# A change to a kernel

A Trainium2 kernel in raw Bass. Each change is traced through the code before it is run; then its result is given, and at the end why.

## The inputs

From the reference program:

~~~python
D_MODEL = 1024
BATCH = 1
SEQ = 256
DEPTH = 1
CHUNK = 64
Q_BLOCK = 128
RMS_EPS = 1e-6
ROPE_THETA = 10000.0
MAX_STREAM_OFFSET_CHUNKS = 512
DA_HEADS = 8
DA_HEAD_DIM = 64
DA_QK_WIDTH = DA_HEADS * 2 * DA_HEAD_DIM
DA_V_DIM = 2 * DA_HEAD_DIM
DA_V_WIDTH = DA_HEADS * DA_V_DIM
MLA_HEADS = 8
MLA_Q_RANK = 384
MLA_KV_RANK = 256
MLA_NOPE_DIM = 128
MLA_ROPE_DIM = 64
MLA_V_DIM = 128
MLA_QK_DIM = MLA_NOPE_DIM + MLA_ROPE_DIM
MLA_V_WIDTH = MLA_HEADS * MLA_V_DIM
IN_SPLITS = (DA_QK_WIDTH, DA_QK_WIDTH, DA_V_WIDTH, MLA_Q_RANK, MLA_KV_RANK, MLA_ROPE_DIM,
             D_MODEL, D_MODEL)
IN_COLS = sum(IN_SPLITS)
D_FF = ((8 * D_MODEL // 3 + 255) // 256) * 256
RET_HEADS = 8
RET_QK_DIM = 64
RET_V_DIM = 128
DSA_HEADS = 8
DSA_HEAD_DIM = 64
DSA_KV_LATENT = 128
IDX_HEADS = 8
IDX_DIM = 64
IDX_TOPK = 256
N_BUCKETS = 32
MAX_DISTANCE = 128
N_GROUPS = 4
EXPERTS_PER_GROUP = 4
N_EXPERTS = N_GROUPS * EXPERTS_PER_GROUP
EXPERT_FF = 256
EXPERT_TOPK = 2
MOE_BLOCK = 4096
def setup_inputs(seed=0):
    out = dict(first_inputs(seed))
    for name, value in second_inputs(seed + 1).items():
        if name != "x":
            out[name + "_2"] = value
    return out
def setup_inputs(seed=0):
    import zlib
    import numpy as np
    out = dict(_drawn_inputs(seed))
    spreads = {}
    factors = {'q_a_norm': 6.802,
     'kv_a_norm': 4.676,
     'b_ada_2': 8.0,
     'norm_mix_g_2': 5.597,
     'ret_gn_g_2': 8.0,
     'dsa_kv_norm_g_2': 8.0,
     'rel_bias_2': 6.849,
     'b_gate_2': 8.0,
     'norm_ffn_g_2': 5.275,
     'b_group_router_2': 8.0,
     'b_expert_router_2': 8.0}
    for name, (base, spread) in spreads.items():
        noise = np.random.default_rng([zlib.crc32(name.encode()), seed]).standard_normal(out[name].shape)
        drawn = base * np.exp(spread * noise) if base else spread * noise
        out[name] = __import__('jax').numpy.asarray(drawn.astype(out[name].dtype))
    for name, factor in factors.items():
        out[name] = (out[name] * factor).astype(out[name].dtype)
    return out
~~~

## The kernel

This version passes the check below. Parts that the changes do not touch are left out, as marked.

~~~python
from contextlib import ExitStack
import numpy as np
import concourse.bass as bass
from concourse import mybir
F32 = mybir.dt.float32
F32R = mybir.dt.float32r
I32 = mybir.dt.int32
ALU = mybir.AluOpType
ACT = mybir.ActivationFunctionType
AX = mybir.AxisListType
P = 128
D = 1024
S = 256
NT = S // P
# ... lines 15 to 17 left out
W = 512
# ... lines 19 to 24 left out
EPS = 1e-6
# ... lines 26 to 28 left out
QR, KVR, ROPE, NOPE = 384, 256, 64, 128
MLA_QK = NOPE + ROPE
# ... lines 31 to 33 left out
EW = 256
N_FFN = DFF // EW
N_EXP = 16
# ... lines 37 to 45 left out
TWO_PI_PARTS = (6.28125, 0.0019350051879882812, 3.01991598819e-07)
ROUND = 12582912.0
SM_DA, SM_CQ, SM_CKV, SM_LT, SM_B, SM_END = 0, 128, 512, 768, 896, 916
JOBS = [("x1", D, EPS, 2, 2), ("cq", QR, EPS, 2, 2), ("ckv", KVR, EPS, 2, 2)]
JOBS += [(f"da{n}", 2 * DA_HD, EPS, 2, 2) for n in range(HEADS)]
JOBS += [("wo.0", D, EPS, 2, 1), ("wo.1", D, EPS, 2, 1), ("x2", D, EPS, 2, 2)]
# ... lines 52 to 58 stand in the diff
IDX_FILL = [1] * 5 + [0] * 3
RET_FILL = [1] * 9
DSA_FILL = [2, 1, 0, 1, 0, 2, 1, 1, 1, 1]
ROTATED_AT = (3, 5)
KEY_ROTATED_AT = (2, 4)
# ... lines 64 to 70 left out
def shape_constants():
    c = np.zeros((P, C_END + X_END), np.float32)
    c[:, C_ID:C_ID + P] = np.eye(P, dtype=np.float32)
    k = np.arange(P)[:, None]
    q = np.arange(S)[None, :]
    d0 = np.abs(q - k).astype(np.float32)
    d0[(k // CHUNK) > (q // CHUNK)] = 1e30
    c[:, C_DIST:C_DIST + S] = d0
    d1 = np.abs(q[:, :P] - k).astype(np.float32)
    d1[(k // CHUNK) > (q[:, :P] // CHUNK)] = 1e30
    c[:, C_DIST + S:C_DIST + SC_W] = d1
    half = np.arange(32, dtype=np.float32)
    f2 = np.power(np.float32(10000.0), -(half * np.float32(2.0)) / np.float32(64)).astype(np.float32)
    for t in range(NT):
        ang = (np.arange(P, dtype=np.float32) + np.float32(t * P))[:, None] * f2[None, :]
        c[:, C_COS2 + 32 * t:C_COS2 + 32 * t + 32] = np.cos(ang.astype(np.float64))
        c[:, C_SIN2 + 32 * t:C_SIN2 + 32 * t + 32] = np.sin(ang.astype(np.float64))
    inv = np.float32(1.0) / np.power(np.float32(10000.0), half * np.float32(2.0 / 64)).astype(np.float32)
    c[:, C_FREQ:C_FREQ + 32] = inv
    c[:, C_W4:C_W4 + 4] = np.arange(4, 0, -1)
    c[:, C_W16:C_W16 + 16] = np.arange(16, 0, -1)
    x = c[:, C_END:]
    x[:, X_BEFORE:X_BEFORE + P] = np.triu(np.ones((P, P), np.float32), 1)
    x[:, X_COUNT:X_COUNT + P] = np.arange(P)
    x[:, X_COEF:X_COEF + 30] = np.array([row for _, row in CHOICES], np.float32).ravel()
    x[:, X_BASE:X_BASE + 10] = [base for base, _ in CHOICES]
    rel = np.arange(REL_W) - (S - 1)
    nb = BUCKETS // 2
    n = np.abs(rel)
# ... lines 100 to 195 left out
AHEAD = 6
# ... lines 197 to 200 left out
def down_unit(p):
    return U_MOE + 4 if p == 0 else N_UNITS - 2 if p == N_EXP - 1 else gate_up_unit(p + 1) + 4
# ... lines 203 to 232 left out
class Counted:
    def __init__(self, engine, done):
        self.engine, self.done, self.n = engine, done, 0
    def __call__(self, instruction):
        self.mark(instruction)
        self.wait()
# ... lines 239 to 241 left out
    def wait(self):
        self.engine.wait_ge(self.done, self.n)
def two_blocks(nc, ins, consts, one_hot_d, small_d, lambda_d, router_d, rel_rows, out):
    ctx = ExitStack()
    with ctx:
        homes = {}
        def sb(name, shape, dt=F32):
# ... lines 249 to 267 left out
        mod = sb("mod", [P, 6 * D])
        rows = sb("rows", [P, 4, D])
# ... lines 270 to 283 left out
        act_junk = idk_t[:, :].bitcast(mybir.dt.bfloat16)
# ... lines 285 to 303 left out
        xn, _ = carve(0, NT, D)
# ... lines 305 to 341 left out
        y_first = [mod[:, 4 * D:5 * D], rows[:, 0, :]]
# ... lines 343 to 367 left out
        y_bank = [[lin[:, 2, :], lin[:, 3, :]], [sco[:, 0, :], sco[:, 1, :]]]
# ... lines 369 to 374 left out
        def st(name, a=0, n=None):
            at, size = cols[name]
            return stat[:, at + a:at + (size if n is None else a + n)]
# ... lines 378 to 390 left out
        def ss(name, a):
            return stat[:, jobs[name][1] + a:jobs[name][1] + a + 1]
        def rstd(name, t):
            if name not in jobs:
                name, t = f"{name}.{t}", 0
            at = jobs[name][1] + jobs[name][4] + t
            return stat[:, at:at + 1]
# ... lines 398 to 400 left out
        used = sem("units_used")
# ... lines 402 to 407 left out
        rows_in = [sem(f"rows{r}_landed") for r in range(3)]
# ... lines 409 to 430 left out
        sq_act = sem("squares_by_act")
# ... lines 432 to 440 left out
        x_ready = sem("residual_updated")
        xn_ready = sem("normalised_rows_ready")
# ... lines 443 to 472 left out
        gates_known = sem("gates_known")
        y_first_done = sem("first_expert_sums_ready")
        y_first_out = sem("first_expert_sums_gated")
# ... lines 476 to 488 left out
        y_done = sem("expert_sums_ready")
# ... lines 490 to 492 left out
        stored = sem("output_stored")
# ... lines 494 to 521 left out
        def _(sp):
            def free_slot(u, shift=0, looped=False):
                if u >= NSLOT or looped:
                    sp.wait_ge(lo_ready, u - NSLOT + 1 + shift)
            def load(name, col=None, shift=0, first=None, looped=False, parts=None):
                weight, c0, width, nk = LOADS[name]
                u = BLOCKS[name][1] if first is None else first
                src = k_tiles(weight)
                for part in range(-(-nk // UK)):
# ... lines 531 to 545 left out
                    sp.dma_start(dst, src[:, part * UK:part * UK + n, where]).then_inc(landed[u % NSLOT], 16)
                    u += 1
            def load_slice(u, e, down, shift=0):
                if not down:
                    for half in range(2):
                        for w in ("w_ffn_gate", "w_ffn_up"):
                            free_slot(u, shift)
                            src = k_tiles(w)[:, 4 * half:4 * half + 4, bass.ds(e * EW, EW)]
# ... lines 554 to 556 left out
                else:
                    for k in range(2):
                        free_slot(u, shift)
                        src = ins["w_ffn_down"][0, bass.ds(e * EW + k * P, P), :]
                        sp.dma_start(raw[:, u % NSLOT, :], src).then_inc(landed[u % NSLOT], 16)
# ... lines 562 to 577 left out
            def free_raw(u):
# ... lines 579 to 581 left out
                if before < U_MOE:
                    sp.wait_ge(lo_ready, before + 1)
                else:
                    sp.wait_ge(used, before + 1)
            def load_gate_up(p, e):
                u = gate_up_unit(p)
                for half in range(2):
                    for w in ("w_exp_gate_2", "w_exp_up_2"):
                        free_raw(u)
                        src = ins[w][0, bass.ds(e, 1)].rearrange("e (k p) n -> p (e k) n", p=P)
                        sp.dma_start(raw_tiles(u)[:, 0, :].rearrange("p (k n) -> p k n", k=4),
                                     src[:, 4 * half:4 * half + 4, :]).then_inc(landed[RAW_AT[u][0]], 16)
                        u += 1
            def load_down(p, e):
                u = down_unit(p)
                for k in range(2):
                    free_raw(u)
                    src = ins["w_exp_down_2"][0, bass.ds(e, 1)].rearrange("e f n -> (e f) n")
                    sp.dma_start(raw_tiles(u)[:, 0, :], src[k * P:(k + 1) * P, :]).then_inc(landed[RAW_AT[u][0]], 16)
                    u += 1
            def load_experts():
                load_gate_up(0, 0)
                sp.wait_ge(evac["dve"], BLOCKS["gt3"][4])
                load_down(0, 0)
                sp.wait_ge(scored, 3 * HEADS)
                sp.wait_ge(used, BLOCKS["xo1"][1])
                sp.wait_ge(xn_ready, 3 * NT)
                sp.wait_ge(bases_ready, 1)
# ... lines 610 to 623 left out
            sp.dma_start(cst[:, 0:P], consts[:, 0:P]).then_inc(ident_in, 16)
            sp.dma_start(x[:, 0, :], ins["x"][0, 0:P, :]).then_inc(x_in[0], 16)
# ... lines 626 to 628 left out
            sp.dma_start(x[:, 1, :], ins["x"][0, P:S, :]).then_inc(x_in[1], 16)
            load("in0", parts=(2, 3))
            load("in1")
            with sp.Fori(1, 2) as i:
                for j in range(2):
                    load("in0", i * (2 * W) + j * W, i * 8, BLOCKS["in0"][1] + 4 * j, True)
            def load_early(n):
                if n == 0:
                    sp.wait_ge(rows_used, 1)
                if n == 1:
                    sp.wait_ge(roped_qk, 1)
                if n >= 3:
                    sp.wait_ge(ada_done, n - 2)
                c = slice(n // DK * D, (n // DK + 1) * D)
                sp.dma_start(early_slots[n % 3], ins["w_ada_2"][0, n % DK * P:(n % DK + 1) * P, c])\
# ... lines 644 to 650 left out
            sp.dma_start(rows[:, 1, :], row_source("ln_mix_post")).then_inc(rows_in[1], 16)
            load("wo0")
            sp.wait_ge(ada_done, 2 * DK)
            sp.dma_start(rows[:, 2, :], row_source("ln_ffn_pre")).then_inc(rows_in[2], 16)
            sp.dma_start(rows[:, 3, :], row_source("ln_ffn_post")).then_inc(rows_in[2], 16)
            load("wo1")
            load_mlp("FFN", N_FFN)
            with sp.Fori(0, 3) as i:
# ... lines 659 to 662 left out
            sp.wait_ge(rows_used, 4)
            gate_src = bass.AP(ins["b_gate_2"].tensor, 0, [[0, P], [1, 2 * D]])
            sp.dma_start(rows[:, 2:4, :].rearrange("p a n -> p (a n)"), gate_src).then_inc(rows_in[2], 16)
            for n in range(4):
                load(f"gt{n}")
            sp.wait_ge(rows_used, 5)
            sp.dma_start(rows[:, 0, :], row_source("norm_ffn_g_2")).then_inc(rows_in[0], 16)
            sp.dma_start(rows[:, 1, :], row_source("norm_final_g_2")).then_inc(rows_in[1], 16)
            for name in ("ro0", "ro1", "do0", "do1", "xo0", "xo1"):
                load(name)
# ... lines 673 to 680 stand in the diff
                return bass.AP(table.tensor, table.offset, [table.ap[0]] + [[0, n] for n in dims] + [[1, 32]])
            n = groups * 64
            by_cos = temp[:, 0, 0:n].rearrange("p (g a n) -> p g a n", g=groups, a=2)
            by_sin = temp[:, 1, 0:n].rearrange("p (g a n) -> p g a n", g=groups, a=2)
            step.mark(engine.tensor_tensor(by_cos, v, over(cos, groups, 2), ALU.mult))
            step.mark(engine.tensor_tensor(by_sin[:, :, 0, :], v[:, :, 1, :], over(nsin, groups), ALU.mult))
            step(engine.tensor_tensor(by_sin[:, :, 1, :], v[:, :, 0, :], over(sin, groups), ALU.mult))
            step(engine.tensor_tensor(v if out is None else out, by_cos, by_sin, ALU.add))
        @block.gpsimd
        def _(pool):
            step = Counted(pool, pool_step)
            step(pool.memset(st("neg_half"), -0.5))
            pool.memset(ones[:, :], 1.0).then_inc(mod_clear, 1)
            def clear_rows(n, c):
                pool.memset(mod[:, c], 0.0).then_inc(mod_clear, 1)
                pool.wait_ge(mod_clear, n)
                pool.dma_start(mod[0:1, c], ins["b_ada_2"][:, c]).then_inc(bias_in, 16)
# ... lines 698 to 715 left out
            def norm_job(name):
# ... lines 717 to 721 left out
                else:
                    pool.wait_ge(sq_act, n_act)
# ... lines 724 to 758 left out
            def ada_early(n):
# ... lines 760 to 767 left out
                pool.tensor_tensor(acc, acc, early_slots[n % 3], ALU.add).then_inc(ada_done, 1)
# ... lines 769 to 778 left out
            pool.dma_start(rows[:, 0, :], row_source("norm_mix_g_2")).then_inc(pool_rows_in[0], 16)
            pool.dma_start(rows[:, 1, :], row_source("ret_gn_g_2")).then_inc(pool_rows_in[1], 16)
# ... lines 781 to 786 left out
            pool.wait_ge(x_ready, 2 * NT)
# ... lines 788 to 808 left out
            for h in range(HEADS):
# ... lines 810 to 813 left out
                pool.tensor_tensor(b[:, P:SC_W], rel_b[h], sel_mask[:, P:SC_W], ALU.add).then_inc(bm_ready, 1)
# ... lines 815 to 819 left out
        def _(act):
            split_at = [0]
            unit_at = [0]
            sq_at = [0]
            def split(u, shift=0, looped=False):
                if u >= U_MOE:
# ... lines 826 to 830 left out
                    if n == 2:
                        act.wait_ge(used, HI_AT[u + 1][1] + 1)
                    act.activation(hi_tiles(u, n), raw_tiles(u, n), ACT.Copy).then_inc(hi_ready, n)
# ... lines 834 to 836 left out
                if u >= NSLOT or looped:
                    act.wait_ge(used, u - NSLOT + 1 + shift)
                act.activation(w_hi[:, s, :], raw[:, s, :], ACT.Copy).then_inc(hi_ready, 1)
            def split_to(n):
                while split_at[0] < min(n, N_UNITS):
                    split(split_at[0])
                    split_at[0] += 1
# ... lines 844 to 854 left out
            def evacuate(name):
                number, u0, units, _, _ = BLOCKS[name]
                act.wait_ge(used, u0 + units)
# ... lines 858 to 872 left out
                for t in range(NT):
                    if kind == "in" and n >= 8:
                        c = (n - 8) * W
                        i = act.activation(gate1[:, t, c:c + W], lin[:, bank + t, :], ACT.Tanh,
                                           scale=st("half_r", t, 1))
                    elif kind == "in" and n < 6:
                        i = act.activation(qkv[:, t, n * W:(n + 1) * W], lin[:, bank + t, :], ACT.Copy,
                                           scale=rstd("x1", t))
# ... lines 881 to 891 left out
            def gate_tanh(name):
# ... lines 893 to 895 left out
                act.activation(g, g, ACT.Tanh, scale=0.5).then_inc(tanh_ready, 1)
            def block_loop(first, pairs, target, scale=lambda t: 1.0, start=None):
                number, u0, units, _, _ = BLOCKS[first]
                assert u0 + LEAD <= split_at[0] <= u0 + 4 and unit_at[0] == u0
                def pair(i, looped):
                    for j in range(2):
# ... lines 902 to 907 left out
                        act.wait_ge(used, i * 8 + (u0 + 4 * j + 4))
                        act.nop()
                        bank = 2 * ((number + j) % 2)
                        for t in range(NT):
                            e = act.activation(target[:, t, bass.ds(i * (2 * W) + j * W, W)],
                                               lin[:, bank + t, :], ACT.Copy, scale=scale(t))
# ... lines 914 to 921 left out
            def turned_hi(name, hi, k0, nk):
                act.wait_ge(turned, TURNS[name][0] + 1)
                src = bank_of(name)[:, 0:nk * S].rearrange("p (k n) -> p k n", k=nk)
                act.activation(hi[:, k0:k0 + nk, :], src, ACT.Copy).then_inc(turn_hi, 1)
            def rows_hi(label, t, scale=1.0):
                for g in (2 * t, 2 * t + 1):
                    act.wait_ge(turned, TURNS[f"{label}.{g}"][0] + 1)
                    act.activation(a_hi[:, 4 * (g % 2):4 * (g % 2) + 4, t * P:(t + 1) * P],
                                   bank_of(f"{label}.{g}").rearrange("p (k n) -> p k n", k=4), ACT.Copy, scale=scale)\
                        .then_inc(turn_hi, 1)
            def turned_copy(name, targets):
                act.wait_ge(turned, TURNS[name][0] + 1)
# ... lines 934 to 948 stand in the diff
                    act.wait_ge(mixed, n - 1)
                for j in range(comps):
                    for t in range(NT):
                        c = slice(0, P) if t == 0 else slice(P, SC_W)
                        k = 4 * (n % 2) + 2 * t + j
                        dst = probs[:, n % 2, j, c]
                        if comps == 2:
                            src = sco[:, j, c]
                        elif n < 2 * HEADS:
                            src = sco[:, n % 2, c]
                        else:
                            src = dst
                        i = act.activation(dst, src, ACT.Exp, bias=st("nmax", k, 1), accum_out=st("rsum", k, 1))
# ... lines 962 to 966 left out
            def gained_hi(g):
                act.wait_ge(turned, TURNS[f"x1.{g}"][0] + 1)
                for k in range(4):
                    kt = 4 * (g % 2) + k
                    i = act.activation(a_hi[:, kt, g // 2 * P:(g // 2 + 1) * P], bank_of(f"x1.{g}")[:, k * P:(k + 1) * P],
                                       ACT.Copy, scale=gain_col[:, kt:kt + 1])
                i.then_inc(turn_hi, 1)
            act.wait_ge(pool_step, 1)
            act.activation(st("route", 30, 1), st("neg_half", 0, 1), ACT.Copy)
# ... lines 976 to 982 left out
            squares("x1", [x[:, t, :] for t in range(NT)])
            gained_hi(2)
            gained_hi(3)
            def start_step(k):
                if k == 3:
                    act.wait_ge(consts_in, 96)
                    act.activation(c_col[:, :], probs[:, 0, 0, 0:DK], ACT.Silu).then_inc(silu_c, 1)
                    act.activation(router_hi[:, :, :], router[:, :, :], ACT.Copy).then_inc(route_hi, 1)
# ... lines 991 to 994 left out
                if k == 4:
                    act.wait_ge(lam_in, 1)
                    act.activation(st("lam", 2, 2), st("lam", 0, 2), ACT.Exp).then_inc(lam_exp, 1)
# ... lines 998 to 1015 left out
            def shift_copied(n0, n1):
                for n in range(n0, n1):
                    act.wait_ge(shift_summed, n + 1)
                    act.activation(mod[:, n * W:(n + 1) * W], sco[:, n % 2, :], ACT.Copy).then_inc(shift_out, 1)
# ... lines 1020 to 1044 left out
            scale = MLA_QK ** -0.5
# ... lines 1046 to 1081 left out
            act.wait_ge(used, u_next)
# ... lines 1083 to 1088 left out
            act.wait_ge(x_ready, NT)
            squares("x2", [x[:, t, :] for t in range(NT)])
            def silu_step(scale, u_end, shift=0):
                act.wait_ge(used, u_end + shift)
                for t in range(NT):
                    act.activation(act_s[:, t, :], lin[:, t, 0:EW], ACT.Silu, scale=scale(t)).then_inc(silud, 1)
# ... lines 1095 to 1131 left out
            act.wait_ge(used, u_next)
            squares("ffn.1", [sco[:, 0:2, :]])
            act.wait_ge(x_ready, NT + 1)
# ... lines 1135 to 1138 left out
            for n in range(2):
                act.wait_ge(early_summed, n + 1)
                act.activation(mod[:, (6 + n) * W:(7 + n) * W], lin[:, n, :], ACT.Copy).then_inc(early_out, 1)
            act.wait_ge(x_ready, NT + 2)
# ... lines 1143 to 1222 left out
            act.wait_ge(used, BLOCKS["xo1"][1])
            split_to(u_next + 2)
            act.wait_ge(x_ready, 2 * NT + 1)
# ... lines 1226 to 1228 left out
            act.wait_ge(x_ready, 2 * NT + 2)
# ... lines 1230 to 1233 left out
            act.wait_ge(xn_ready, 3 * NT)
            for t in range(NT):
                act.activation(xn_hi[:, t, :], xn[:, t, :], ACT.Copy).then_inc(rows_hi_ready, 1)
            def first_silu(t):
                if t == 0:
                    act.wait_ge(first_rows, 6)
                else:
                    act.wait_ge(used, gate_up_unit(0) + 4)
                act.activation(act_s[:, t, :], lin[:, t, 0:EW], ACT.Silu).then_inc(silud, 1)
            def first_turn_hi(t):
                act.wait_ge(turned, TURNS[("moe0", "moe0b")[t]][0] + 1)
                c = slice(t * P, (t + 1) * P)
                act.activation(b_hi[:, 0:2, c], turn[:, 0, :].rearrange("p (k n) -> p k n", k=2)[:, :, c], ACT.Copy)\
                   .then_inc(turn_hi, 1)
            def expert_silu(p):
                act.wait_ge(used, gate_up_unit(p) + 4)
                for t in range(NT if dense(p) else 1):
                    act.activation(act_s[:, t, :], lin[:, t, 0:EW], ACT.Silu).then_inc(silud, 1)
            def expert_hi(p):
                act.wait_ge(turned, TURNS[f"moe{p}"][0] + 1)
                n = S if dense(p) else P
                act.activation(b_hi[:, 0:2, 0:n], turn[:, 0, 0:2 * n].rearrange("p (k n) -> p k n", k=2), ACT.Copy)\
                   .then_inc(turn_hi, 1)
            def side(p, step):
                for name in SIDE.get((p, step), ()):
                    act.wait_ge(side_filled, SIDE_ORDER.index(name) + 1)
                    if name.startswith("gather"):
                        act.activation(xc_hi[:, int(name[6:]), :], turn[:, 1, 0:SP_W], ACT.Copy).then_inc(side_hi, 1)
                    elif name.startswith("spread"):
                        c = slice(int(name[6:]) * P, (int(name[6:]) + 1) * P)
                        act.activation(spread[:, :, c], turn[:, 1, 0:SP_W].rearrange("p (q n) -> p q n", q=n_small),
                                       ACT.Copy).then_inc(side_free, 1)
                    else:
                        act.activation(slot_gate[:, 0:N_EXP - DENSE], turn[:, 1, 0:N_EXP - DENSE], ACT.Copy)\
                           .then_inc(side_free, 1)
            def slot_sums_hi(p):
                if follows_group(p + 1):
                    act.wait_ge(slots_done, sum(follows_group(a) for a in range(p + 2)))
                else:
                    act.wait_ge(used, down_unit(p) + 2)
                for n in range(2):
                    act.activation(y_hi[:, n * W:(n + 1) * W], y_slots[n], ACT.Copy).then_inc(slots_hi, 1)
# ... lines 1276 to 1278 left out
            act.activation(mix[0:20, 0:S], sco[0:20, 0, 0:S], ACT.Copy).then_inc(routed_out, 1)
            first_turn_hi(0)
            first_silu(1)
            first_turn_hi(1)
            act.wait_ge(route_in, 1)
            act.activation(route_x, route_x, ACT.Exp).then_inc(route_e, 1)
            split_to(u + 1)
            act.wait_ge(route_in, 2)
            act.activation(route_y, route_y, ACT.Exp).then_inc(route_e, 1)
# ... lines 1288 to 1308 stand in the diff
            side(0, "gate_up")
            split_to(u + AHEAD + 4)
            for p in range(1, N_EXP):
                u = gate_up_unit(p + 1) + AHEAD
                expert_hi(p)
                for kt in (1, 3, 5):
# ... lines 1315 to 1317 left out
                        slot_sums_hi(p)
                split_to(u + 4)
                if p + 1 < N_EXP:
                    expert_silu(p + 1)
                side(p, "gate_up")
                split_to(u + 6)
# ... lines 1324 to 1332 stand in the diff
            unit_at = [0]
            step = Counted(dve, dve_step)
            def split(u, shift=0):
                if u >= U_MOE:
                    n = 1 if u < U_PAIRS else 2
# ... lines 1338 to 1347 left out
            def split_to(n):
                while split_at[0] < min(n, N_UNITS):
                    split(split_at[0])
                    split_at[0] += 1
# ... lines 1352 to 1359 left out
            def evacuate(name):
                number, u0, units, _, _ = BLOCKS[name]
                dve.wait_ge(used, u0 + units)
# ... lines 1363 to 1367 left out
                if kind == "gt":
                    dve.wait_ge(rows_in[2], 48)
                    bias = rows[:, 2 + n // 2, (n % 2) * W:(n % 2) * W + W]
                    for t in range(NT):
                        i = dve.tensor_tensor(gate2[:, t, c], lin[:, bank + t, :], bias, ALU.add)
# ... lines 1373 to 1391 left out
            def merge_rows(name, gate, t):
# ... lines 1393 to 1396 left out
                dve.tensor_tensor(gate[:, t, c], gate[:, t, c], gate[:, t, cb], ALU.add).then_inc(merged, 1)
            def merge_last(name, gate, label, next_block, count):
# ... lines 1399 to 1404 left out
                dve.wait_ge(used, u_next)
# ... lines 1406 to 1421 left out
            def ada_part(g0, i, k):
# ... lines 1423 to 1427 left out
                dve.scalar_tensor_tensor(out=acc, in0=ada_slots[k % n_s], scalar=c_col[:, k:k + 1], in1=acc,
                                         op0=ALU.mult, op1=ALU.add).then_inc(ada_done, 1)
# ... lines 1430 to 1447 left out
            def turned_lo(name, hi, lo, k0, nk):
                turn_pairs[0] += 1
                dve.wait_ge(turn_hi, turn_pairs[0])
                src = bank_of(name)[:, 0:nk * S].rearrange("p (k n) -> p k n", k=nk)
                up = hi[:, k0:k0 + nk, :].bitcast(F32)
                dve.tensor_tensor(lo[:, k0:k0 + nk, :], src, up, ALU.subtract).then_inc(freed["dve"], 1)
            def rows_lo(label, t, scale=None):
                for g in (2 * t, 2 * t + 1):
# ... lines 1456 to 1458 left out
                    src = bank_of(f"{label}.{g}").rearrange("p (k n) -> p k n", k=4)
# ... lines 1460 to 1498 left out
            def row_sums(n):
                dve.wait_ge(expd, n + 1)
                k = 4 * (n % 2)
                dve.reciprocal(st("rinv", k, 4)[:, 0:4:2], st("rsum", k, 4)[:, 0:4:2]).then_inc(mixed, 1)
            def gained(t, gain):
                return dve.tensor_tensor(xn[:, t, :], x[:, t, :], gain, ALU.mult)
            def modulated(name, t, shift):
                wait_norm(f"{name}.{t}")
                dve.scalar_tensor_tensor(out=xn[:, t, :], in0=xn[:, t, :], scalar=rstd(name, t), in1=shift,
                                         op0=ALU.mult, op1=ALU.add).then_inc(xn_ready, 1)
            def weighted(t, banks, gain, name=None):
                for n in range(2):
                    if name is not None:
                        dve.wait_ge(sq_act, jobs[f"{name}.{t}"][5] + min(0, n + 1 - jobs[f"{name}.{t}"][4]))
                    step.mark(dve.tensor_tensor(xn[:, t, n * W:(n + 1) * W], banks[n], gain[:, n * W:(n + 1) * W],
                                                ALU.mult))
            def add_normed(name, t):
                wait_norm(f"{name}.{t}")
                step.wait()
                dve.scalar_tensor_tensor(out=x[:, t, :], in0=xn[:, t, :], scalar=rstd(name, t), in1=x[:, t, :],
                                         op0=ALU.mult, op1=ALU.add).then_inc(x_ready, 1)
# ... lines 1520 to 1547 left out
            step.wait()
            step.mark(dve.tensor_scalar(kmul[:, 0:64], half, 1.0 / (2 * np.pi), 0.25, ALU.mult, ALU.add))
            step.mark(dve.tensor_scalar(kmul[:, 64:128], two, 1.0 / (2 * np.pi), None, ALU.mult))
            step.wait()
# ... lines 1552 to 1603 left out
            for i in range(HEADS + 2):
# ... lines 1605 to 1624 left out
                if i < HEADS:
# ... lines 1626 to 1636 left out
                    step.wait()
# ... lines 1638 to 1678 left out
            def wo_rows(t):
                add_normed("wo", t)
                dve.wait_ge(x_ready, t + 1)
                gained(t, rows[:, 2, :]).then_inc(xn_ready, 1)
# ... lines 1683 to 1687 left out
            dve.wait_ge(used, u_next)
# ... lines 1689 to 1693 left out
            dve.wait_ge(xn_ready, NT)
# ... lines 1695 to 1754 left out
            dve.wait_ge(x_ready, NT + 1)
            step(gained(0, mod[:, D:2 * D]))
            dve.wait_ge(used, u_next)
# ... lines 1758 to 1761 left out
            dve.wait_ge(x_ready, 2 * NT)
# ... lines 1763 to 1788 left out
            for i in range(HEADS):
# ... lines 1790 to 1798 left out
                step.wait()
# ... lines 1800 to 1806 left out
            step.wait()
# ... lines 1808 to 1829 left out
            for i in range(HEADS + 3):
# ... lines 1831 to 1843 left out
                if 1 <= i <= HEADS:
# ... lines 1845 to 1851 left out
                    step.wait()
# ... lines 1853 to 1856 left out
            step.wait()
            dve.nop().then_inc(ret_done, 1)
            for i in range(HEADS + 2):
# ... lines 1860 to 1862 left out
                if i < HEADS:
# ... lines 1864 to 1868 left out
                    dve.scalar_tensor_tensor(out=probs[:, h, 0, :], in0=sco[:, h, 0:SC_W], scalar=64 ** -0.5,
                                             in1=probs[:, h, 1, :], op0=ALU.mult, op1=ALU.add).then_inc(copied, 1)
# ... lines 1871 to 1900 left out
            def gain_v(t):
                dve.wait_ge(x_ready, 2 * NT + t + 1)
# ... lines 1903 to 1909 left out
            dve.wait_ge(used, u_next)
# ... lines 1911 to 1949 left out
            step.wait()
# ... lines 1951 to 1963 left out
            step.wait()
# ... lines 1965 to 1978 left out
            step.wait()
# ... lines 1980 to 2009 left out
            step.wait()
# ... lines 2011 to 2015 left out
            step.wait()
            step(dve.tensor_tensor(st("gates"), r_oh, r_em, ALU.add))
            dve.nop().then_inc(gates_known, 1)
            def expert_hidden(p):
                tokens = NT if dense(p) else 1
                silus[0] += tokens
                dve.wait_ge(silud, silus[0])
                for t in range(tokens):
                    if dense(p):
                        gate = gates_p[:, N_EXP * t + WORK[p]:N_EXP * t + WORK[p] + 1]
                    else:
                        gate = slot_gate[:, WORK[p] - DENSE:WORK[p] - DENSE + 1]
                    i = dve.scalar_tensor_tensor(out=hid[:, t, :], in0=act_s[:, t, :], scalar=gate,
                                                 in1=lin[:, t, EW:2 * EW], op0=ALU.mult, op1=ALU.mult)
                i.then_inc(hid_ready, 1)
# ... lines 2031 to 2047 left out
            gate_in = per(st("gates"), N_EXP)
            gate_out = per(gates_p, N_EXP)
            def by_choice_of(first, terms):
                n = terms[0][2]
                out = gate_out[:, :, first:first + n]
                for a, (at, scalar, _) in enumerate(terms):
                    if a == 0:
                        step(dve.tensor_scalar(out, gate_in[:, :, at:at + n], scalar, None, ALU.mult))
                    else:
                        i = dve.scalar_tensor_tensor(out=out, in0=gate_in[:, :, at:at + n], scalar=scalar, in1=out,
                                                     op0=ALU.mult, op1=ALU.add)
# ... lines 2059 to 2065 left out
            by_choice_of(12, [(12, pick(9), 4), (8, pick(6), 4)])
            dve.nop().then_inc(gates_ready, 1)
            def slot_sums_lo(p):
                q = small_group(p)
                for n in range(2):
                    dve.wait_ge(slots_hi, 2 * q + n + 1)
# ... lines 2072 to 2081 stand in the diff
                u = gate_up_unit(p + 1) + AHEAD
                expert_lo(p)
                for kt in (1, 3, 5):
                    split_to(u + 1 + kt // 2)
                    side(p, kt)
                    if kt == 3 and closes_group(p) and follows_group(p + 1):
                        slot_sums_lo(p)
                if p in (1, 2):
                    t = p - 1
                    dve.wait_ge(y_first_out, 2 * NT)
                    dve.wait_ge(freed["act"], TURNS["ad11"][2])
                    step(dve.tensor_tensor(y_first[t], y_first[t], mod[:, 5 * D:6 * D], ALU.mult))
                    step(dve.tensor_tensor(x[:, t, :], x[:, t, :], y_first[t], ALU.add))
                split_to(u + 4)
                if p + 1 < N_EXP:
                    expert_hidden(p + 1)
                side(p, "gate_up")
                split_to(u + 6)
                side(p, "down")
                if closes_group(p) and not follows_group(p + 1):
# ... lines 2102 to 2117 stand in the diff
            unit_at = [0]
            def three(dst, l_hi, l_lo, r_hi, r_lo, start, stop):
                pe.matmul(dst, l_hi, r_hi, start=start, stop=False)
                pe.matmul(dst, l_hi, r_lo, start=False, stop=False)
                return pe.matmul(dst, l_lo, r_hi, start=False, stop=stop)
# ... lines 2123 to 2135 left out
            def column_unit(name, part):
# ... lines 2137 to 2146 left out
                i.then_inc(used, 1)
            def product_unit(name, part, shift=0, first=None, tokens=(0, 1)):
# ... lines 2149 to 2180 left out
                if 1 in tokens:
                    i.then_inc(used, 1)
# ... lines 2183 to 2194 left out
            def unit_rest(name, part, t):
# ... lines 2196 to 2202 left out
                if t == 1:
                    i.then_inc(used, 1)
# ... lines 2205 to 2336 left out
            pe.transpose(sco[:, 0, 0:DK], rows[0:DK, 0, 0:P], ident[0:DK, 0:DK]).then_inc(gain_turned, 1)
# ... lines 2338 to 2438 left out
            def mlp(name, label, n, rows_label, count):
                u = BLOCKS[name][1]
                turn0, _, freed0 = TURNS[f"{label}0"]
                def gate_up(u, shift=0):
                    for half in range(2):
# ... lines 2444 to 2452 left out
                        i.then_inc(used, 2)
                def first_gate_up(u):
                    for t in range(NT):
                        dst = lin[:, t, :].rearrange("p (a n) -> p a n", a=2)
                        c = slice(t * P, (t + 1) * P)
                        for half in range(2):
# ... lines 2459 to 2475 left out
                            if t == 1:
                                i.then_inc(used, 2)
                def last_down(e, u):
# ... lines 2479 to 2487 left out
                    for t in range(NT):
                        c = slice(t * P, (t + 1) * P)
                        for k in range(2):
# ... lines 2491 to 2498 left out
                            if t == 1:
                                i.then_inc(used, 1)
# ... lines 2501 to 2509 left out
                def down(e, u, first=False, shift=0, shift_e=0):
                    pe.wait_ge(freed["dve"], freed0 + e + shift_e)
                    for k in range(2):
# ... lines 2513 to 2520 left out
                        i.then_inc(used, 1)
# ... lines 2522 to 2681 left out
            def first_gate_up():
                u = gate_up_unit(0)
                for t in range(NT):
# ... lines 2685 to 2688 left out
                    for half in range(2):
# ... lines 2690 to 2708 left out
                        if t == 1:
                            i.then_inc(used, 2)
                    if t == 0:
                        i.then_inc(first_rows, 1)
            def first_down():
# ... lines 2714 to 2716 left out
                for t in range(NT):
                    pe.wait_ge(freed["dve"], TURNS[("moe0", "moe0b")[t]][2])
                    c = slice(t * P, (t + 1) * P)
                    for k in range(2):
# ... lines 2721 to 2726 left out
                        if t == 1:
                            i.then_inc(used, 1)
                    if t == 0:
                        i.then_inc(y_first_done, 1)
# ... lines 2731 to 2760 left out
            def expert_gate_up(p):
                u = gate_up_unit(p)
                q = small_group(p)
                for half in range(2):
# ... lines 2765 to 2768 left out
                    for k in range(4):
# ... lines 2770 to 2780 left out
                        if kt == 3 or kt == 7:
                            i.then_inc(used, 2)
                        side(p - 1, kt)
                side(p - 1, "gate_up")
            def gate_up_after_group(p):
                u = gate_up_unit(p)
                for t in range(NT):
# ... lines 2788 to 2790 left out
                    for half in range(2):
# ... lines 2792 to 2797 left out
                        if t == 1:
                            i.then_inc(used, 2 + 2 * half)
# ... lines 2800 to 2807 left out
            def expert_down(p):
                u = down_unit(p)
                q = small_group(p)
                pe.wait_ge(freed["dve"], TURNS[f"moe{p}"][2])
                if p == 1:
                    pe.wait_ge(y_first_out, 2 * NT)
                for k in range(2):
                    pe.wait_ge(lo_ready, u + k + 1)
                    wh, wl = hi_tiles(u + k)[:, 0, :], lo_tiles(u + k)[:, 0, :]
                    for n in range(2):
                        wc = slice(n * W, (n + 1) * W)
                        if q is None:
                            for t in range(NT):
                                c = slice(t * P, (t + 1) * P)
                                i = three(y_bank[t][n], b_hi[:, k, c], b_lo[:, k, c], wh[:, wc], wl[:, wc],
# ... lines 2823 to 2826 left out
                    if not follows_group(p + 1):
                        i.then_inc(used, 1)
                    elif k == 1:
                        i.then_inc(slots_done, 1)
            def last_down(p):
                u = down_unit(p)
                pe.wait_ge(turn_hi, HI_MADE[f"moe{p}"])
                pe.wait_ge(hi_ready, u + 2)
                for k in range(2):
                    for n in range(2):
                        pe.matmul(y_bank[0][n], b_hi[:, k, 0:P], hi_tiles(u + k)[:, 0, n * W:(n + 1) * W], start=False,
                                  stop=False)
                pe.wait_ge(freed["dve"], TURNS[f"moe{p}"][2])
# ... lines 2840 to 2854 stand in the diff
                    for t in range(NT):
                        to = spread[:, q, t * P:(t + 1) * P]
                        pe.matmul(y_bank[t][n], to, y_hi[:, n * W:(n + 1) * W], start=False, stop=False)
                        pe.matmul(y_bank[t][n], to, y_lo[:, n * W:(n + 1) * W], start=False, stop=False)
            banks_free("xo0")
# ... lines 2860 to 2863 left out
            for p in range(1, N_EXP - 1):
# ... lines 2865 to 2879 left out
            expert_turn(N_EXP - 1)
            last_down(N_EXP - 1)
# ... lines 2882 to 2886 left out
def kernel(**inputs):
# ... lines 2888 to 2890 left out
    a = {name: np.ascontiguousarray(value) for name, value in inputs.items()}
# ... lines 2892 to 2912 left out
~~~

## The check

Each version is built for the chip and then run in the instruction-level simulator with its race detector on. The run must end, and the outputs must be finite and agree with the reference within bounds. A version can fail by a data race, a semaphore race, a deadlock, NaN or inf, wrong values, a read of memory that it has not written, or a refusal by the build. The simulator fills memory that was never written with NaN and refuses most reads of bytes that still belong to an earlier tile.

## Change 1, to the kernel above

~~~diff
--- before.py
+++ after.py
@@ -52,7 +52,7 @@
 JOBS += [("ffn.0", D, EPS, 1, 1), ("ffn.1", D, EPS, 1, 1), ("u.0", D, EPS, 1, 1), ("u.1", D, EPS, 1, 1)]
 JOBS += [("lt", P, EPS, 2, 2)]
 JOBS += [(f"ret{n}", 1, GN_EPS, 4, 2) for n in range(HEADS)]
-JOBS += [("v.0", D, EPS, 1, 1), ("v.1", D, EPS, 1, 1), ("fin.0", D, EPS, 1, 1), ("fin.1", D, EPS, 1, 1)]
+JOBS += [("v.0", D, EPS, 1, 1), ("v.1", D, EPS, 1, 1), ("fin.0", D, EPS, 1, 1), ("fin.1", D, EPS, 2, 1)]
 JOB_NAMES = [j[0] for j in JOBS]
 DA_FILL = [(1, 1, 1)] * 6 + [(0, 1, 1)] * 3 + [(0, 1, 0)]
 MLA_FILL = [0] + [1] * 9
@@ -673,8 +673,10 @@
             load_experts()
             out_d = out[0].rearrange("(t p) n -> p t n", p=P)
             for t in range(NT):
-                sp.wait_ge(xn_ready, 3 * NT + t + 1)
-                sp.dma_start(out_d[:, t, :], xn[:, t, :]).then_inc(stored, 16)
+                for n in range(1 + t):
+                    c = slice(n * W, (n + 1) * W) if t else slice(0, D)
+                    sp.wait_ge(xn_ready, 3 * NT + t + n + 1)
+                    sp.dma_start(out_d[:, t, c], xn[:, t, c]).then_inc(stored, 16)
             sp.wait_ge(stored, 16 * NT)
         def rotate(engine, step, temp, v, cos, sin, nsin, groups, out=None):
             def over(table, *dims):
@@ -934,15 +936,17 @@
                 for dst, src, scale in targets:
                     i = act.activation(dst, src, ACT.Copy, scale=scale)
                 i.then_inc(freed["act"], 1)
+            def square(name, a, src):
+                if sq_at[0]:
+                    act.wait_ge(sq_act, sq_at[0])
+                sq_at[0] += 1
+                junk = act_junk[:, 0:int(np.prod(src.shape[1:]))]
+                if len(src.shape) == 3:
+                    junk = junk.rearrange("p (a n) -> p a n", a=src.shape[1])
+                act.activation(junk, src, ACT.Square, accum_out=ss(name, a)).then_inc(sq_act, 1)
             def squares(name, sources):
                 for a, src in enumerate(sources):
-                    if sq_at[0]:
-                        act.wait_ge(sq_act, sq_at[0])
-                    sq_at[0] += 1
-                    junk = act_junk[:, 0:int(np.prod(src.shape[1:]))]
-                    if len(src.shape) == 3:
-                        junk = junk.rearrange("p (a n) -> p a n", a=src.shape[1])
-                    act.activation(junk, src, ACT.Square, accum_out=ss(name, a)).then_inc(sq_act, 1)
+                    square(name, a, src)
             def exps(n, comps):
                 act.wait_ge(masked, n + 1)
                 if n >= 2:
@@ -1288,21 +1292,15 @@
             split_to(u + 2)
             side(0, "down")
             split_to(u + 4)
-            def y_first_gated(t):
-                if t == 0:
-                    act.wait_ge(gates_known, 1)
-                    act.wait_ge(y_first_done, 1)
-                else:
-                    act.wait_ge(used, down_unit(0) + 2)
-                for n in range(2):
-                    act.activation(y_first[t][:, n * W:(n + 1) * W], y_bank[t][n], ACT.Copy,
-                                   scale=st("gates", N_EXP * t, 1)).then_inc(y_first_out, 1)
             side(0, 1)
-            y_first_gated(0)
+            act.wait_ge(gates_known, 1)
+            act.wait_ge(y_first_done, 1)
+            for n in range(2):
+                act.activation(y_first[0][:, n * W:(n + 1) * W], y_bank[0][n], ACT.Copy,
+                               scale=st("gates", 0, 1)).then_inc(y_first_out, 1)
             side(0, 3)
-            y_first_gated(1)
+            split_to(u + AHEAD)
             act.activation(st("route", 30, 1), st("neg_half", 0, 1), ACT.Silu)
-            split_to(u + AHEAD)
             side(0, 5)
             split_to(u + AHEAD + 2)
             expert_silu(1)
@@ -1324,9 +1322,11 @@
                 side(p, "down")
                 if closes_group(p) and not follows_group(p + 1):
                     slot_sums_hi(p)
-            for t in range(NT):
-                act.wait_ge(x_ready, 3 * NT + t + 1)
-                squares(f"fin.{t}", [x[:, t, :]])
+            act.wait_ge(x_ready, 3 * NT + 1)
+            squares("fin.0", [x[:, 0, :]])
+            for n in range(2):
+                act.wait_ge(x_ready, 3 * NT + 2 + n)
+                square("fin.1", n, x[:, 1, n * W:(n + 1) * W])
         @block.vector
         def _(dve):
             split_at = [0]
@@ -2072,10 +2072,14 @@
                     dve.tensor_tensor(y_lo[:, n * W:(n + 1) * W], y_slots[n],
                                       y_hi[:, n * W:(n + 1) * W].bitcast(F32), ALU.subtract).then_inc(slots_lo, 1)
             side(0, 3)
+            dve.wait_ge(used, down_unit(0) + 2)
+            for n in range(2):
+                dve.tensor_scalar(y_first[1][:, n * W:(n + 1) * W], y_bank[1][n], st("gates", N_EXP, 1), None,
+                                  ALU.mult).then_inc(y_first_out, 1)
             split_to(u + AHEAD)
             side(0, 5)
+            expert_hidden(1)
             split_to(u + AHEAD + 2)
-            expert_hidden(1)
             side(0, "gate_up")
             split_to(u + AHEAD + 4)
             for p in range(1, N_EXP):
@@ -2102,16 +2106,22 @@
                     slot_sums_lo(p)
             dve.wait_ge(freed["act"], TURNS["ad11"][2])
             for t in range(NT):
-                dve.wait_ge(y_done, t + 1)
-                weighted(t, y_bank[t], mod[:, 5 * D:6 * D])
-                step.wait()
-                dve.tensor_tensor(x[:, t, :], x[:, t, :], xn[:, t, :], ALU.add).then_inc(x_ready, 1)
-            dve.wait_ge(x_ready, 4 * NT)
+                for n in range(2):
+                    c, cm = slice(n * W, (n + 1) * W), slice(5 * D + n * W, 5 * D + (n + 1) * W)
+                    dve.wait_ge(y_done, 2 * t + n + 1)
+                    step(dve.tensor_tensor(xn[:, t, c], y_bank[t][n], mod[:, cm], ALU.mult))
+                    if t == 1:
+                        dve.tensor_tensor(x[:, t, c], x[:, t, c], xn[:, t, c], ALU.add).then_inc(x_ready, 1)
+                if t == 0:
+                    dve.tensor_tensor(x[:, t, :], x[:, t, :], xn[:, t, :], ALU.add).then_inc(x_ready, 1)
+            dve.wait_ge(x_ready, 4 * NT + 1)
             dve.wait_ge(rows_in[1], 32)
             for t in range(NT):
                 wait_norm(f"fin.{t}")
-                dve.scalar_tensor_tensor(out=xn[:, t, :], in0=x[:, t, :], scalar=rstd("fin", t), in1=rows[:, 1, :],
-                                         op0=ALU.mult, op1=ALU.mult).then_inc(xn_ready, 1)
+                for n in range(1 + t):
+                    c = slice(n * W, (n + 1) * W) if t else slice(0, D)
+                    dve.scalar_tensor_tensor(out=xn[:, t, c], in0=x[:, t, c], scalar=rstd("fin", t), in1=rows[:, 1, c],
+                                             op0=ALU.mult, op1=ALU.mult).then_inc(xn_ready, 1)
         @block.tensor
         def _(pe):
             turn_at = [0]
@@ -2840,15 +2850,15 @@
                 pe.wait_ge(lo_ready, u + 2)
                 for t in range(NT):
                     c = slice(t * P, (t + 1) * P)
-                    for k in range(2):
-                        for n in range(2):
+                    for n in range(2):
+                        for k in range(2):
                             wh, wl = (v(u + k)[:, 0, n * W:(n + 1) * W] for v in (hi_tiles, lo_tiles))
                             if t == 0:
                                 pe.matmul(y_bank[t][n], b_hi[:, k, c], wl, start=False, stop=False)
                                 i = pe.matmul(y_bank[t][n], b_lo[:, k, c], wh, start=False, stop=k == 1)
                             else:
                                 i = three(y_bank[t][n], b_hi[:, k, c], b_lo[:, k, c], wh, wl, False, k == 1)
-                    i.then_inc(y_done, 1)
+                        i.then_inc(y_done, 1)
             def spread_sums(q):
                 for n in range(2):
                     pe.wait_ge(slots_lo, 2 * q + n + 1)
~~~

### Trace

1. Hunks in order.
 - JOBS: `fin.1` goes from one partial sum to two, which moves `stat` columns and the `sq_act` count.
 - Sync engine: the output goes out as one DMA for t=0 and two for t=1, on `xn_ready` and `stored`.
 - ACT: `square` is factored out of `squares`.
 - ACT: `y_first_gated(1)` is removed and `split_to(u + AHEAD)` moves earlier.
 - ACT tail: three squares, on `x_ready` 7, 8, 9.
 - DVE: it now writes `y_first[1]` (`rows[:, 0, :]`) from `y_bank[1]` (`sco` 0 and 1). `expert_hidden(1)` moves ahead of a split.
 - DVE tail: work by halves, on `y_done`, `x_ready`, `xn_ready`.
 - PE: the k and n loops of `last_down` are swapped, and `y_done` rises per half.

2. JOBS. `("wo.0", D, EPS, 2, 1)` already has the two-sum, one-rstd form. `rstd("fin", 1)` resolves to job `fin.1` with t = 0, at jobs[1] + jobs[4], behind the sums. `ss("fin.1", 0)` and `ss("fin.1", 1)` fill both sum columns. The body of `norm_job` is left out; the form it must handle is one already in use.

3. `square`. Each call waits for `sq_at[0]` squares, then raises the count, as the old loop did. For `x[:, 1, 0:512]` the shape is [128, 512], so the junk is 512 bf16 elements, smaller than before. `fin.1` adds two to `sq_act`, matching its new count. Nothing is lost by the refactor.

4. Could `y_first[1]` on DVE read an unfinished bank? It is preceded by `dve.wait_ge(used, down_unit(0) + 2)`, the same value ACT waited for. `first_down` raises `used` at t=1 after both halves are written. The gate is made by DVE itself under `step(dve.tensor_tensor(st("gates"), r_oh, r_em, ALU.add))`, which waits for completion, so the scalar is not stale. One PSUM input with an SBUF pointer scalar is legal on VectorE, and the output is fp32 SBUF.

5. Do the moved increments still add up? `y_first_out` gets two from ACT (t=0) and two from DVE (t=1), total 4. The printed waits are `pe.wait_ge(y_first_out, 2 * NT)` at p == 1 and the DVE wait of 4. Only all four increments meet 4, so the mixture of engines does not matter. PE cannot overwrite `sco` 0 and 1 for expert 1 before 4. ACT reads `lin` 2 and 3 while DVE reads `sco`, which are different tensors and banks.

6. `rows[:, 0, :]` held `norm_ffn_g_2`. Its printed reloads are far earlier, and the new writer waits on PE work that depends on normalised rows made from it. The gain's reading lines are left out. Readers of the result at p=2 come after the wait of 4, so that data has landed.

7. Does the new DVE wait close a cycle? `down_unit(0)` is U_MOE+4, so the wait is for PE to finish unit U_MOE+5. Before it DVE has run through `side(0, 3)`, and the later `split_to(u + AHEAD)` concerns units further on. The starting `u` is left out; the loop's `u = gate_up_unit(p + 1) + AHEAD` suggests `gate_up_unit(1)`. On that reading, units u to u+3 for expert 1 lie inside `split_to(u + AHEAD)`, so `expert_hidden(1)` can be reached with PE supplied. ACT's `expert_silu(1)` waits for `used` at `gate_up_unit(1) + 4`, which does not need the lo split of u+6. No cycle appears.

8. ACT loses its wait for `used, down_unit(0) + 2`. Its next split writes hi tiles; the two-unit case carries its own `act.wait_ge(used, HI_AT[u + 1][1] + 1)`, while part of `split` is left out. `expert_silu(1)` waits for a later unit. No printed line leans on the removed wait.

9. `last_down`. The increment sits after the k loop: (0,0) gives 1, (0,1) gives 2, (1,0) gives 3, (1,1) gives 4. DVE waits 2t+n+1 = 1, 2, 3, 4. The k=0, k=1 order within a bank still ends on `stop`, and every matmul has `start=False`, so no written bits are cleared by the swap. PE writing `lin` 3 while DVE reads `lin` 2 touches different 2 KiB banks, which the Trainium skill's PSUM page calls clean.

10. DVE tail. `step` waits after each product. For t=0 one whole-row add gives `x_ready` 7; for t=1 the two halves give 8 and 9. ACT waits 7, 8, 9, and DVE waits `4 * NT + 1` = 9 before overwriting `xn`. The adds that read `xn` are therefore complete before the final writes.

11. Output waits. Final `xn` writes raise `xn_ready` to 7 (t=0), then 8 and 9 (t=1). The sync engine waits 3·2+0+0+1 = 7, then 6+1+0+1 = 8, then 9. Slices are 0:1024, 0:512, 512:1024. Each DMA reads finished data.

12. What closes `stored`? Three DMAs now each do `.then_inc(stored, 16)`: the total is 48. The unchanged line is `sp.wait_ge(stored, 16 * NT)`, which is 32. All three are issued before this wait, with no wait on `stored` between them, so all three can be in flight.

13. Can different increments meet 32? The first and second DMA can, or the first and third, or the second and third. Partial engine counts from all three can sum to 32 too. The Trainium skill's DMA page says that completion is not FIFO per issuing engine, and warns of exactly this when DMAs in flight share a semaphore. So the wait no longer proves that the output has landed, and even at best the third DMA is unawaited. Before the change two DMAs gave 32 and only the full count could pass.

14. Does anything after it repair this? The next printed line is `def rotate`, outside the sync stream's sequence; no later wait on `stored` is printed. The values themselves would be right once the DMAs finish, so wrong numbers or NaN are less likely than a report about the semaphore.

15. Weighing. The counts on `y_done`, `x_ready`, `xn_ready`, `sq_act` and `y_first_out` agree. The sole disagreement is `stored`: 48 given, 32 awaited, three unordered increments in flight. That fits a wait that different increments can meet. Doubt remains on whether the detector treats same-queue DMAs as ordered. The forecast is a semaphore race at the last wait.

Verdict before the run: it fails with a semaphore race (chance of passing: 30 in 100).

### Result

The version failed with a semaphore race.

~~~text
SemaphoreRace: SP (I-9355) waits for semaphore $217 output_stored >= 32, which can be met by SP (I-924) (incremented it to 16), SP (I-926) (incremented it to 32) and also by SP (I-926) (incremented it to 32), SP (I-928) (incremented it to 48): on hardware the wait may pass after either.
~~~

## Trying a fix

Steps 12 and 13 found it: I-924, I-926 and I-928 are the three output DMAs, which bring `output_stored` to 16, 32 and 48, while I-9355 is `sp.wait_ge(stored, 16 * NT)`, a wait for 32. The repair must await the full 48, which is `16 * (NT + 1)`.

~~~diff
--- before.py
+++ after.py
@@ -678,5 +678,5 @@
                     sp.wait_ge(xn_ready, 3 * NT + t + n + 1)
                     sp.dma_start(out_d[:, t, c], xn[:, t, c]).then_inc(stored, 16)
-            sp.wait_ge(stored, 16 * NT)
+            sp.wait_ge(stored, 16 * (NT + 1))
         def rotate(engine, step, temp, v, cos, sin, nsin, groups, out=None):
             def over(table, *dims):
~~~

The loop issues one DMA for t=0 and two for t=1, so `stored` ends at 48 and only all three completions meet the new wait. No increment is left uncounted, whatever order they land in. The patch adds no semaphore and no space. The remaining risk is a second fault that the message hid, in left-out lines such as `norm_job` or the banks; the printed counts on `y_done`, `x_ready`, `xn_ready` and `y_first_out` agree. Chance of passing: 88 in 100.

The patched version passed the check.

The run confirms that a wait for all three increments passes the check; the patched version was not run on a chip. The patch cures the fault and gives up nothing: the split stores stay, with no wait on `stored` between them. "The repair must await the full 48" is too strong, since a separate semaphore for each DMA, each awaited, would also do. No run tested the other hunks alone.

## Why change 1 failed

The Trainium skill's DMA page gives the deciding rule: completion is not FIFO per issuing engine, and only the full increment shows that data has landed. Before the change two DMAs raised `stored`, so its wait was for the whole total, which no subset could meet.

On a chip the wait can pass while output rows are still being written, since 32 can also be met by partial counts of all three. No later wait on `stored` is printed. Whether the end of the program would cover the late write is not run and not stated, so harm is open.

The trace in hindsight. The forecast was right, and steps 12 and 13 decided it. Step 7 rested on a left-out starting `u`, and steps 2, 6 and 8 touched left-out lines (`norm_job`, the gain's readers, part of `split`); the patched version changes only the final wait, so those places passed the check as written. Step 15's doubt, whether the detector treats same-queue DMAs as ordered, is settled for these three stores by the message: the second and third completions can meet the wait without the first.

To carry over. When a change adds increments to a semaphore, as by splitting a DMA into several, recount the total and compare it with every wait on that semaphore, the closing one included, even where the wait lies outside the changed lines. A wait for less than the total does not race when each increment that it leaves out is ordered after the wait or after the increments that it counts; here the three stores were ordered in neither way.
